# Attention front of phase 1: the ReLU half of the stick-breaking scan staged in a PSUM bank for the `u == 1` key unit

A Trainium2 kernel in raw Bass, reviewed for correctness before it was run.

## The reference

~~~python
import jax, jax.numpy as jnp
from jax import lax
import numpy as np
D_MODEL = 1024
BATCH = 1
SEQ = 1024
DEPTH = 1
MIX_WIDTH = D_MODEL
ATTN_HEADS = 8
HEAD_DIM = 64
ATTN_WIDTH = ATTN_HEADS * HEAD_DIM
CONV_WIDTH = MIX_WIDTH - ATTN_WIDTH
CONV_KERNEL = 31
IN_COLS = 3 * ATTN_WIDTH + 2 * CONV_WIDTH
Q_BLOCK = 128
PEER_HEADS = 8
PEER_KEY_DIM = 128
PEER_HALF = PEER_KEY_DIM // 2
N_KEYS = 128
N_EXPERTS = N_KEYS * N_KEYS
PEER_TOPK = 16
PEER_CHUNK = 128
EPS = 1e-6
kernel_name = "hymba_sbattn_conformer_peer"
def rms_norm(x, g):
    xf = x.astype(jnp.float32)
    y = xf * lax.rsqrt(jnp.mean(xf * xf, axis=-1, keepdims=True) + EPS)
    return (y * g.astype(jnp.float32)).astype(x.dtype)
def layer_norm(x, g, b):
    xf = x.astype(jnp.float32)
    mu = jnp.mean(xf, axis=-1, keepdims=True)
    xc = xf - mu
    var = jnp.mean(xc * xc, axis=-1, keepdims=True)
    y = xc * lax.rsqrt(var + EPS) * g.astype(jnp.float32) + b.astype(jnp.float32)
    return y.astype(x.dtype)
def stick_breaking_attention(q, k, v):
    B, H, S, hd = q.shape
    qf, kf, vf = q.astype(jnp.float32), k.astype(jnp.float32), v.astype(jnp.float32)
    scale = hd ** -0.5
    key_pos = jnp.arange(S)
    n_blocks = S // Q_BLOCK
    def block(i):
        start = i * Q_BLOCK
        qb = lax.dynamic_slice_in_dim(qf, start, Q_BLOCK, axis=2)
        z = jnp.einsum('bhqd,bhkd->bhqk', qb, kf) * scale
        q_pos = start + jnp.arange(Q_BLOCK)
        mask = key_pos[None, :] < q_pos[:, None]
        log_keep = jnp.where(mask, jax.nn.log_sigmoid(-z), 0.0)
        later = lax.cumsum(log_keep, axis=3, reverse=True) - log_keep
        att = jnp.where(mask, jnp.exp(jax.nn.log_sigmoid(z) + later), 0.0)
        return jnp.einsum('bhqk,bhkd->bhqd', att, vf)
    out = lax.map(block, jnp.arange(n_blocks))
    out = out.transpose(1, 2, 0, 3, 4).reshape(B, H, S, hd)
    return out.astype(q.dtype)
def conformer_conv(u, conv_w, conv_b, ln_g, ln_b):
    a, gate = jnp.split(u, 2, axis=-1)
    h = a * jax.nn.sigmoid(gate)
    h = lax.conv_general_dilated(
        h, conv_w[:, None, :], window_strides=(1,),
        padding=[(CONV_KERNEL - 1, 0)],
        dimension_numbers=('NWC', 'WIO', 'NWC'),
        feature_group_count=CONV_WIDTH) + conv_b
    h = layer_norm(h, ln_g, ln_b)
    return jax.nn.silu(h)
def hybrid_mixer(x, norm_g, w_in, q_norm_g, k_norm_g, attn_out_g, conv_w, conv_b,
                 conv_ln_g, conv_ln_b, w_out):
    B, S, _ = x.shape
    xn = rms_norm(x, norm_g)
    proj = jnp.einsum('bsd,de->bse', xn, w_in)
    q, k, v, c = jnp.split(proj, [ATTN_WIDTH, 2 * ATTN_WIDTH, 3 * ATTN_WIDTH], axis=-1)
    q = rms_norm(q.reshape(B, S, ATTN_HEADS, HEAD_DIM), q_norm_g).transpose(0, 2, 1, 3)
    k = rms_norm(k.reshape(B, S, ATTN_HEADS, HEAD_DIM), k_norm_g).transpose(0, 2, 1, 3)
    v = v.reshape(B, S, ATTN_HEADS, HEAD_DIM).transpose(0, 2, 1, 3)
    o_attn = stick_breaking_attention(q, k, v).transpose(0, 2, 1, 3).reshape(B, S, ATTN_WIDTH)
    o_attn = rms_norm(o_attn, attn_out_g)
    o_conv = conformer_conv(c, conv_w, conv_b, conv_ln_g, conv_ln_b)
    mixed = jnp.concatenate([o_attn, o_conv], axis=-1)
    return x + jnp.einsum('bse,ed->bsd', mixed, w_out)
def peer_ffn(xn, wq, sub_k1, sub_k2, u_tab, v_tab):
    B, S, D = xn.shape
    xt = xn.reshape(-1, PEER_CHUNK, D)
    k1 = sub_k1.astype(jnp.float32)
    k2 = sub_k2.astype(jnp.float32)
    def chunk(xc):
        qh = jnp.einsum('cd,de->ce', xc, wq).reshape(-1, PEER_HEADS, PEER_KEY_DIM).astype(jnp.float32)
        s1 = jnp.einsum('chd,hnd->chn', qh[..., :PEER_HALF], k1)
        s2 = jnp.einsum('chd,hnd->chn', qh[..., PEER_HALF:], k2)
        v1, i1 = lax.top_k(s1, PEER_TOPK)
        v2, i2 = lax.top_k(s2, PEER_TOPK)
        cand = (v1[..., :, None] + v2[..., None, :]).reshape(-1, PEER_HEADS, PEER_TOPK * PEER_TOPK)
        cidx = (i1[..., :, None] * N_KEYS + i2[..., None, :]).reshape(-1, PEER_HEADS, PEER_TOPK * PEER_TOPK)
        top_s, pos = lax.top_k(cand, PEER_TOPK)
        experts = jnp.take_along_axis(cidx, pos, axis=-1)
        gates = jax.nn.softmax(top_s, axis=-1)
        u_sel = u_tab[experts]
        act = jax.nn.gelu(jnp.einsum('chkd,cd->chk', u_sel, xc).astype(jnp.float32), approximate=False)
        w = (gates * act).astype(xc.dtype)
        v_sel = v_tab[experts]
        return jnp.einsum('chk,chkd->cd', w, v_sel)
    y = lax.map(chunk, xt)
    return y.reshape(B, S, D)
def setup_inputs(seed: int = 0) -> dict:
    key = jax.random.key(seed)
    ks = jax.random.split(key, 16)
    f32 = jnp.float32
    n = lambda k, shape, s: (jax.random.normal(k, shape, f32) * s)
    gain = lambda k, shape: 1.0 + 0.01 * jax.random.normal(k, shape, f32)
    return {
        "x": jax.random.normal(ks[0], (BATCH, SEQ, D_MODEL), f32),
        "norm_mix_g": gain(ks[1], (DEPTH, D_MODEL)),
        "w_in": n(ks[2], (DEPTH, D_MODEL, IN_COLS), D_MODEL ** -0.5),
        "q_norm_g": gain(ks[3], (DEPTH, HEAD_DIM)),
        "k_norm_g": gain(ks[4], (DEPTH, HEAD_DIM)),
        "attn_out_g": gain(ks[5], (DEPTH, ATTN_WIDTH)),
        "conv_w": n(ks[6], (DEPTH, CONV_KERNEL, CONV_WIDTH), CONV_KERNEL ** -0.5),
        "conv_b": n(ks[7], (DEPTH, CONV_WIDTH), 0.01),
        "conv_ln_g": gain(ks[8], (DEPTH, CONV_WIDTH)),
        "conv_ln_b": n(ks[9], (DEPTH, CONV_WIDTH), 0.01),
        "w_out": n(ks[10], (DEPTH, MIX_WIDTH, D_MODEL), MIX_WIDTH ** -0.5),
        "norm_ffn_g": gain(ks[11], (DEPTH, D_MODEL)),
        "peer_wq": n(ks[12], (DEPTH, D_MODEL, PEER_HEADS * PEER_KEY_DIM), D_MODEL ** -0.5),
        "peer_k1": n(ks[13], (DEPTH, PEER_HEADS, N_KEYS, PEER_HALF), PEER_HALF ** -0.5),
        "peer_k2": n(ks[14], (DEPTH, PEER_HEADS, N_KEYS, PEER_HALF), PEER_HALF ** -0.5),
        "peer_u": n(jax.random.fold_in(ks[15], 0), (DEPTH, N_EXPERTS, D_MODEL), D_MODEL ** -0.5),
        "peer_v": n(jax.random.fold_in(ks[15], 1), (DEPTH, N_EXPERTS, D_MODEL), PEER_HEADS ** -0.5),
    }
def reference(x, norm_mix_g, w_in, q_norm_g, k_norm_g, attn_out_g, conv_w, conv_b,
              conv_ln_g, conv_ln_b, w_out, norm_ffn_g, peer_wq, peer_k1, peer_k2,
              peer_u, peer_v):
    h = x
    for l in range(DEPTH):
        h = hybrid_mixer(h, norm_mix_g[l], w_in[l], q_norm_g[l], k_norm_g[l], attn_out_g[l],
                         conv_w[l], conv_b[l], conv_ln_g[l], conv_ln_b[l], w_out[l])
        h = h + peer_ffn(rms_norm(h, norm_ffn_g[l]), peer_wq[l], peer_k1[l], peer_k2[l],
                         peer_u[l], peer_v[l])
    return h
_drawn_inputs = setup_inputs
def setup_inputs(seed=0):
    import zlib
    import numpy as np
    out = dict(_drawn_inputs(seed))
    spreads = {}
    factors = {'norm_mix_g': 3.718,
     'q_norm_g': 6.516,
     'k_norm_g': 7.229,
     'attn_out_g': 23.767,
     'conv_b': 13.901,
     'conv_ln_g': 33.823,
     'conv_ln_b': 34.447,
     'norm_ffn_g': 21.361}
    for name, (base, spread) in spreads.items():
        noise = np.random.default_rng([zlib.crc32(name.encode()), seed]).standard_normal(out[name].shape)
        drawn = base * np.exp(spread * noise) if base else spread * noise
        out[name] = __import__('jax').numpy.asarray(drawn.astype(out[name].dtype))
    for name, factor in factors.items():
        out[name] = (out[name] * factor).astype(out[name].dtype)
    return out
~~~

## The kernel before

This version passed the check below.

Parts that the change does not touch are left out, as marked.

~~~python
import numpy as np
import concourse.bass as bass
from concourse import mybir
F32 = mybir.dt.float32
BF16 = mybir.dt.bfloat16
I32 = mybir.dt.int32
U32 = mybir.dt.uint32
ALU = mybir.AluOpType
ACT = mybir.ActivationFunctionType
AXX = mybir.AxisListType.X
P = 128
SEQ, D = 1024, 1024
CHUNKS = SEQ // P
KT_D = D // P
HEADS, HD = 8, 64
AW = HEADS * HD
CW = D - AW
AB = AW // P
CB = CW // P
TAPS = 31
HALO = TAPS - 1
COLS = 3 * AW + 2 * CW
BANK = 512
PH, TOPK, NKEYS = 8, 16, 128
HALF = 64
ROWS = PH * TOPK
EPS = 1e-6
NEG = -1.0e30
LOWEST = -3.0e38
RING = {"u": 6, "v": 7}
EARLY = 6 * TOPK
AHEAD = EARLY // TOPK - 1
EARLY_RING = 8
LAG = 20
SLOTS = ROWS
DIAGS = 8
SPREAD = TOPK + 1
ADD_H = (LAG + 4, LAG + 8)
FULL, STUB = 4, 4
WIDE = FULL * TOPK
CANDS = WIDE + (TOPK - FULL) * STUB
ATT0, ATT_STEP = 0, 5
ATT_SOFT, ATT_SUM, ATT_EXP = 2, 4, 5
ATT_T0, ATT_T1, ATT_USE = 6, 7, 8
ATT_END = ATT0 + ATT_STEP * (HEADS - 1) + ATT_USE
UNITS = 2 * HEADS
LEAD = 7
OWN_TAPS = 8
CONV_T, LN_STAT, LN_SCALE, CONV_BACK = (ATT_END + n for n in (-1, 0, 2, 3))
O_MEAN, O_NORM, O_T = (ATT_END + n for n in (1, 2, 3))
MIX, MIX_SLOTS = ATT_END + 6, 16
H_ADD, H_MEAN, H_NORM, H_T = (MIX + MIX_SLOTS + n for n in (0, 1, 3, 4))
QUERY, QUERY_SLOTS = H_T + 2, 18
QUERIED = (QUERY + QUERY_SLOTS // 2 + 1, QUERY + QUERY_SLOTS + 1)
SCORE = (QUERIED[0] + 1, QUERIED[0] + 2, QUERIED[1] + 1, QUERIED[1] + 2)
SEARCH = tuple(SCORE[1] + 1 + 2 * n for n in range(5)) + tuple(SCORE[3] + 1 + 2 * n for n in range(5))
CAND = SEARCH[-1] + 1
BEST = tuple(CAND + 3 + n for n in range(10))
SHIFT, SPLIT, LOOK = BEST[-1] + 1, BEST[-1] + 1, BEST[-1] + 2
LOOKS = 8
EXPERTS = LOOK + LOOKS
GATES = EXPERTS + 1
FRONT_SLOTS = GATES + 1
EARLY_TAPS = range(TAPS - OWN_TAPS)
TAP_SLOTS = ([ATT_END + 5 + n * (SEARCH[0] - ATT_END - 5) // len(EARLY_TAPS) for n in EARLY_TAPS]
             + [ATT0 + ATT_SUM + 2 + ATT_STEP * n for n in range(OWN_TAPS)])
KEY_HALVES = 2 * PH
# ... lines 68 to 91 left out
def build(nc, x, norm_mix_g, w_in, q_norm_g, k_norm_g, attn_out_g, conv_w, conv_b, conv_ln_g,
          conv_ln_b, w_out, norm_ffn_g, peer_wq, peer_k1, peer_k2, peer_u, peer_v, out):
    keep = Map(nc, nc.sbuf_base)
    ident = keep.tile("ident", [P, P], F32)
    ident_b = keep.tile("ident_b", [P, P], BF16)
    mask = keep.tile("mask", [P, P], BF16)
    kT = keep.tile("kT", [P, AB, SEQ], F32)
    vals = keep.tile("vals", [P, CHUNKS, AW], F32)
    keys_T = keep.tile("keys_T", [P, PH, NKEYS], F32)
    NVEC = KT_D + 4 * CB + 2
    vec = keep.tile("vec", [P, NVEC], F32)
    counting = keep.tile("counting", [P, TOPK, PH], BF16)
    taps = keep.tile("taps", [P, CB, TAPS], F32)
    w_kept = keep.tile("w_kept", [P, KT_D, D], F32)
    actT = keep.tile("actT", [P, KT_D, P], F32)
    qT = keep.tile("qT", [P, AB, P], F32)
    conv_in = keep.tile("conv_in", [P, CB, HALO + P], F32)
    acc = keep.tile("acc", [P, CB, P], F32)
    h_res = keep.tile("h_res", [P, D], F32)
    g_ffn = keep.tile("g_ffn", [P, D], F32)
    hn_next = keep.tile("hn_next", [P, D], F32)
    stat = keep.tile("stat", [P, 8], F32)
    gate_sum = keep.tile("gate_sum", [P, 2, PH], F32)
    experts = [keep.tile(f"experts{n}", [P, ROWS], I32) for n in range(2)]
    gates = [keep.tile(f"gates{n}", [P, ROWS], F32) for n in range(2)]
    dots = keep.tile("dots", [P, ROWS], F32)
    late = Map(nc, keep.at)
    wo_sb = late.tile("wo_sb", [P, KT_D, D], F32)
    wq_sb = late.tile("wq_sb", [P, KT_D, D], F32)
    log_keep = [late.tile(f"log_keep{n}", [P, SEQ], F32) for n in range(2)]
    relu_z = [late.tile(f"relu_z{n}", [P, SEQ], F32) for n in range(2)]
    top_v = late.tile("top_v", [P, PH, 2, TOPK], F32)
    top_i = late.tile("top_i", [P, PH, 2, TOPK], U32)
    best_v = late.tile("best_v", [P, PH, TOPK], F32)
    best_i = late.tile("best_i", [P, PH, TOPK], U32)
# ... lines 127 to 133 left out
    qT_spill = nc.dram_tensor("qT_spill", [CHUNKS, P, AW], F32, kind="Internal").ap()
    hT_spill = nc.dram_tensor("hT_spill", [P, CB, HALO + SEQ], F32, kind="Internal").ap()
    psum = nc.alloc_psum_tensor("psum", [P, 8, BANK], F32)
    S = Shared()
# ... lines 138 to 152 left out
    S.row_in = {kind: [nc.alloc_semaphore(f"{kind}_in{n}") for n in range(RING[kind])] for kind in "uv"}
    S.early_in = [nc.alloc_semaphore(f"early_in{n}") for n in range(EARLY_RING)]
    S.dotted = nc.alloc_semaphore("dotted")
    W = Scratch(log_keep[1][:, :].rearrange("p (h t) -> p h t", t=P), log_keep[0][:, 0:PH * CANDS],
                [r[:, :] for r in relu_z], top_v, top_i, best_v, best_i)
    S.q_in = nc.alloc_semaphore("q_in")
    S.c_in = nc.alloc_semaphore("c_in")
    S.wo_loaded = nc.alloc_semaphore("wo_loaded")
    S.tapped = nc.alloc_semaphore("tapped")
    S.conv_T = nc.alloc_semaphore("conv_T")
    S.bn_done = nc.alloc_semaphore("bn_done")
    S.ln_done = nc.alloc_semaphore("ln_done")
    S.ln_eps = nc.alloc_semaphore("ln_eps")
    S.ln_rooted = nc.alloc_semaphore("ln_rooted")
    S.ln_recip = nc.alloc_semaphore("ln_recip")
    S.cn_done = nc.alloc_semaphore("cn_done")
    S.cT_ready = nc.alloc_semaphore("cT_ready")
    S.swished = nc.alloc_semaphore("swished")
    S.z_ready = nc.alloc_semaphore("z_ready")
    S.abs_done = nc.alloc_semaphore("abs_done")
    S.exp_done = nc.alloc_semaphore("exp_done")
    S.ln_done1 = nc.alloc_semaphore("ln_done1")
    S.relu_done = nc.alloc_semaphore("relu_done")
    S.summed = nc.alloc_semaphore("summed")
    S.stick = nc.alloc_semaphore("stick")
    S.att_done = nc.alloc_semaphore("att_done")
    S.att_T = nc.alloc_semaphore("att_T")
    S.att_copied = nc.alloc_semaphore("att_copied")
    S.attended = nc.alloc_semaphore("attended")
    S.o_squared = nc.alloc_semaphore("o_squared")
    S.o_meaned = nc.alloc_semaphore("o_meaned")
    S.o_rooted = nc.alloc_semaphore("o_rooted")
    S.o_recip = nc.alloc_semaphore("o_recip")
    S.o_normed = nc.alloc_semaphore("o_normed")
    S.o_T = nc.alloc_semaphore("o_T")
    S.o_copied = nc.alloc_semaphore("o_copied")
    S.wq_loaded = nc.alloc_semaphore("wq_loaded")
    S.wq_first = nc.alloc_semaphore("wq_first")
    S.g_loaded = nc.alloc_semaphore("g_loaded")
    S.x_in = nc.alloc_semaphore("x_in")
    S.mixed = nc.alloc_semaphore("mixed")
    S.h_done = nc.alloc_semaphore("h_done")
    S.h_squared = nc.alloc_semaphore("h_squared")
    S.h_meaned = nc.alloc_semaphore("h_meaned")
    S.h_rooted = nc.alloc_semaphore("h_rooted")
    S.h_recip = nc.alloc_semaphore("h_recip")
    S.h_normed = nc.alloc_semaphore("h_normed")
    S.h_T = nc.alloc_semaphore("h_T")
    S.h_copied = nc.alloc_semaphore("h_copied")
    S.queried = nc.alloc_semaphore("queried")
    S.queries_copied = nc.alloc_semaphore("queries_copied")
    S.scored = nc.alloc_semaphore("scored")
    S.top8 = nc.alloc_semaphore("top8")
    S.index8 = nc.alloc_semaphore("index8")
    S.replaced = nc.alloc_semaphore("replaced")
    S.top16 = nc.alloc_semaphore("top16")
    S.index16 = nc.alloc_semaphore("index16")
    S.top_floated = nc.alloc_semaphore("top_floated")
    S.cand_done = nc.alloc_semaphore("cand_done")
    S.best8 = nc.alloc_semaphore("best8")
    S.bindex8 = nc.alloc_semaphore("bindex8")
    S.breplaced = nc.alloc_semaphore("breplaced")
    S.best16 = nc.alloc_semaphore("best16")
    S.bindex16 = nc.alloc_semaphore("bindex16")
    S.split = nc.alloc_semaphore("split")
    S.split_i = nc.alloc_semaphore("split_i")
    S.split_t = nc.alloc_semaphore("split_t")
    S.split_j = nc.alloc_semaphore("split_j")
    S.matched = nc.alloc_semaphore("matched")
    S.picked = nc.alloc_semaphore("picked")
    S.folded = nc.alloc_semaphore("folded")
    S.looked = nc.alloc_semaphore("looked")
    S.experts_done = nc.alloc_semaphore("experts_done")
    S.g_shifted = nc.alloc_semaphore("g_shifted")
    S.g_exped = nc.alloc_semaphore("g_exped")
    S.g_summed = nc.alloc_semaphore("g_summed")
    S.g_recip = nc.alloc_semaphore("g_recip")
    S.gates_done = nc.alloc_semaphore("gates_done")
    S.taken = nc.alloc_semaphore("taken")
    S.row_added = nc.alloc_semaphore("row_added")
    S.weighted = nc.alloc_semaphore("weighted")
    S.dve_passed = nc.alloc_semaphore("dve_passed")
# ... lines 235 to 242 left out
def phase0(block, nc, S, base, psum, ident, ident_b, mask, kT, vals, keys_T, w_kept, wo_sb, wq_sb, actT, qT,
# ... lines 244 to 247 left out
    GROUPS = COLS // BANK
    Q, K, V, A, G = range(GROUPS)
    ORDER = (A, G, Q, K, V)
    w_sb = m.tile("w_sb", [P, GROUPS, KT_D, BANK], F32)
    x_in = m.tile("x_in", [P, D], F32)
    xn = m.tile("xn", [P, D], F32)
    xnT = m.tile("xnT", [P, KT_D, P], F32)
    squares = m.tile("squares", [P, 2 * AW], F32)
    qn, kn = squares[:, 0:AW], squares[:, AW:]
    qT_out = m.tile("qT_out", [P, AW], F32)
    sig = m.tile("sig", [P, CW], F32)
    glu = m.tile("glu", [P, CW], F32)
    hT_out = m.tile("hT_out", [P, CB, P], F32)
    rows = m.tile("rows", [P, P], F32)
    taps_turn = Map(nc, m.at)
    taps_row = m.tile("taps_row", [TAPS, CW], F32)
    keys = S.g_ffn[:, :].rearrange("p (h a d) -> p h a d", h=PH, a=2)
    x_stat = m.tile("x_stat", [P, 4], F32)
    qk_stat = m.tile("qk_stat", [P, 4, 2 * HEADS], F32)
    soft = S.hn_next
    relu_attT = S.h_res
    bn = m.tile("first_bn", [P, 6], F32)
    ln_stat = m.tile("first_ln_stat", [P, 8], F32)
    spare = vals[:, CHUNKS - 2:, :].rearrange("p c n -> p (c n)")
    wide = m.tile("first_wide", [P, SEQ], F32)[:, :]
    W = Scratch(spare.rearrange("p (h t) -> p h t", t=P), spare[:, 0:PH * CANDS], [wide, wide],
                taps_turn.tile("first_top_v", [P, PH, 2, TOPK], F32), taps_turn.tile("first_top_i", [P, PH, 2, TOPK], U32),
                m.tile("first_best_v", [P, PH, TOPK], F32), m.tile("first_best_i", [P, PH, TOPK], U32))
    assert m.at <= nc.sbuf_usable_end
    NVEC = vec.shape[1]
    ps = [psum[:, b, :] for b in (0, 1, 4, 4, 1)]
    z_ps = psum[:, 2:4, :].rearrange("p b n -> p (b n)")
    X, Y = psum[:, 2, :], psum[:, 3, :]
# ... lines 281 to 300 left out
    NSMALL = 8
    LAST = CHUNKS - 1
# ... lines 303 to 400 left out
    def _(pe):
# ... lines 402 to 475 left out
        def first_attend():
            pe.wait_ge(S.att_copied, 2 * HEADS)
            pe.wait_ge(hT_copied, 2)
            for a in range(HEADS):
# ... lines 480 to 563 left out
    def _(act):
# ... lines 565 to 638 left out
        def first_weigh():
            act.wait_ge(S.stick, UNITS)
            nc.scalar.activation(soft[:, :], soft[:, :], ACT.Exp).then_inc(S.att_done, UNITS)
        def first_copy_weights():
            act.wait_ge(S.att_T, 2 * HEADS)
            act.wait_ge(S.summed, UNITS)
            nc.scalar.activation(relu_attT[:, :], z_ps, ACT.Copy).then_inc(S.att_copied, 2 * HEADS)
        def first_rms():
            act.wait_ge(S.attended, HEADS)
# ... lines 648 to 719 left out
    def _(dve):
        def norm_x(i):
            dve.wait_ge(x_squared, i + 1)
            if not isinstance(i, int) or i:
                dve.wait_ge(x_rooted, i)
            nc.vector.tensor_scalar(x_stat[:, 1:2], x_stat[:, 0:1], 1.0 / D, EPS, ALU.mult, ALU.add).then_inc(x_meaned, 1)
            dve.wait_ge(x_rooted, i + 1)
            if not isinstance(i, int) or i:
# ... lines 728 to 731 left out
        def norm_qk(i):
# ... lines 733 to 740 left out
            nc.vector.tensor_scalar(qk_stat[:, 1, 0:HEADS], qk_stat[:, 0, 0:HEADS], 1.0, HD * EPS,
                                    ALU.mult, ALU.add).then_inc(qk_meaned, 1)
            nc.vector.tensor_scalar(qk_stat[:, 1, HEADS:], qk_stat[:, 0, HEADS:], 1.0 / HD, EPS,
                                    ALU.mult, ALU.add).then_inc(qk_meaned, 1)
        def scale_qk(i):
            dve.wait_ge(qk_rooted, i + 1)
# ... lines 747 to 750 left out
            for n, (g, to, done, used) in enumerate(((Q, qn, q_normed, qT_ready), (K, kn, k_normed, kT_ready))):
                if not isinstance(i, int) or i:
                    dve.wait_ge(used, i)
                nc.vector.tensor_tensor(to[:, :].rearrange("p (h d) -> p h d", d=HD),
                                        ps[g].rearrange("p (h d) -> p h d", d=HD),
                                        spread(qk_stat[:, 3, n * HEADS:], [[1, HEADS], [0, HD]]),
                                        ALU.mult).then_inc(done, 1)
        def glu_(i):
            dve.wait_ge(gated, i + 1)
# ... lines 760 to 763 left out
        def first_accumulate():
            dve.wait_ge(S.ln_done1, UNITS)
            dve.wait_ge(S.relu_done, UNITS)
            for a in range(HEADS):
                back = slice((a + 1) * P - 1, a * P - 1 if a else None, -1)
                nc.vector.tensor_tensor_scan(soft[:, back], soft[:, back], relu_attT[:, back], 0.0,
                                             ALU.add, ALU.add).then_inc(S.summed, 2)
            dve.wait_ge(S.summed, UNITS)
            nc.vector.tensor_tensor(soft[:, :], z_ps, soft[:, :], ALU.subtract).then_inc(S.stick, UNITS)
        def first_norm_o():
            dve.wait_ge(S.o_squared, 1)
            nc.vector.tensor_scalar(S.stat[:, 1:2], S.stat[:, 0:1], 1.0 / AW, EPS, ALU.mult, ALU.add).then_inc(S.o_meaned, 1)
            dve.wait_ge(S.o_rooted, 1)
            nc.vector.reciprocal(S.stat[:, 3:4], S.stat[:, 2:3]).then_inc(S.o_recip, 1)
            dve.wait_ge(S.o_recip, 1)
            nc.vector.tensor_scalar(o_norm, tC, S.stat[:, 3:4], None, ALU.mult).then_inc(S.o_normed, 1)
        def first_convolve(f, t):
# ... lines 781 to 788 left out
            for c in range(CB):
                if t == 0:
                    nc.vector.tensor_scalar(acc[:, c, :], conv_in[:, c, 0:P], taps[:, c, 0:1],
                                            b_conv[:, c:c + 1], ALU.mult, ALU.add).then_inc(S.tapped, 1)
                else:
                    nc.vector.scalar_tensor_tensor(out=acc[:, c, :], in0=conv_in[:, c, t:t + P],
                                                   scalar=taps[:, c, t:t + 1], in1=acc[:, c, :],
                                                   op0=ALU.mult, op1=ALU.add).then_inc(S.tapped, 1)
        def convolve_first(f, lo, hi):
            for t in range(lo, hi):
                first_convolve(f, t)
        def first_ln():
# ... lines 801 to 804 left out
            dve.wait_ge(S.ln_done, 1)
            nc.vector.tensor_scalar(ln_stat[:, 2:3], ln_stat[:, 1:2], 1.0, EPS, ALU.mult, ALU.add).then_inc(S.ln_eps, 1)
            dve.wait_ge(S.ln_rooted, 1)
            nc.vector.reciprocal(ln_stat[:, 4:5], ln_stat[:, 3:4]).then_inc(S.ln_recip, 1)
            dve.wait_ge(S.ln_recip, 1)
            nc.vector.tensor_scalar(cn, X, ln_stat[:, 0:1], ln_stat[:, 4:5],
                                    ALU.subtract, ALU.mult).then_inc(S.cn_done, 1)
        (add_residual, mean_h, norm_h, search_keys, add_candidates, search_candidates, shift_gates,
         split_positions, look_up, number_experts, finish_gates) = vector_front(nc, dve, S, W, (z_ps, z_ps), None)
        def hn_go_live():
            dve.wait_ge(S.h_normed, 1)
            nc.vector.tensor_copy(hn, S.hn_next[:, :]).then_inc(S.taken, 1)
        def dot_early(lo, hi):
            for e in range(lo, hi):
                if e == 0:
# ... lines 820 to 890 left out
def tensor_front(nc, pe, S, W, z, wo_sb, wq_sb):
    def mix(f, n):
        if n == 0:
            pe.wait_ge(S.stick, UNITS * (f + 1))
            pe.wait_ge(S.o_copied, AB * (f + 1))
            pe.wait_ge(S.swished, CB * (f + 1))
# ... lines 897 to 927 left out
    def score_keys(f, pair):
# ... lines 929 to 936 left out
        for h in (2 * pair, 2 * pair + 1):
            for half in range(2):
                at, rows = half * BANK + h % 4 * NKEYS, slice(half * HALF, (half + 1) * HALF)
                last = nc.tensor.matmul(bank[:, at:at + NKEYS], W.queries[rows, h, :], S.keys_T[rows, h, :],
                                        start=True, stop=True)
# ... lines 942 to 972 left out
def vector_front(nc, dve, S, W, z, rows_through):
# ... lines 974 to 980 left out
    def add_residual(f):
        dve.wait_ge(S.mixed, f + 1)
        dve.wait_ge(S.x_in, 16 * (f + 1))
        nc.vector.tensor_tensor(S.h_res[:, :], z[0], S.h_res[:, :], ALU.add).then_inc(S.h_done, 1)
    def mean_h(f):
        dve.wait_ge(S.h_squared, f + 1)
        if later(f):
            dve.wait_ge(S.h_rooted, f)
        nc.vector.tensor_scalar(S.stat[:, 5:6], S.stat[:, 4:5], 1.0 / D, EPS, ALU.mult, ALU.add).then_inc(S.h_meaned, 1)
    def norm_h(f):
        dve.wait_ge(S.h_rooted, f + 1)
# ... lines 992 to 1031 left out
    BY_RANK = [[PH, TOPK], [1, PH]]
    OF_HEADS = [[1, TOPK], [TOPK, PH]]
    def add_candidates(f, n):
# ... lines 1035 to 1041 left out
        nc.vector.tensor_tensor(
            spread(cand[:, 0, at:], [[CANDS, PH], [cols, rows], [1, cols]]),
            spread(W.top_v[:, 0, 0, first:], [[2 * TOPK, PH], [1, rows], [0, cols]]),
            spread(W.top_v[:, 0, 1, :], [[2 * TOPK, PH], [0, rows], [1, cols]]), ALU.add).then_inc(S.cand_done, 1)
    def search_candidates(f, n):
        stage, part = n // 2, n % 2
# ... lines 1048 to 1068 left out
    def shift_gates(f):
# ... lines 1070 to 1072 left out
        nc.vector.tensor_tensor(S.gates[f % 2][:, :].rearrange("p (h k) -> p h k", k=TOPK), W.best_v[:, :, :],
                                spread(W.best_v[:, 0, 0:1], [[TOPK, PH], [0, TOPK]]), ALU.subtract).then_inc(S.g_shifted, 1)
    def split_positions(f):
        dve.wait_ge(S.bindex16, PH * (f + 1))
# ... lines 1077 to 1080 left out
        nc.vector.scalar_tensor_tensor(out=spread(part_i, BY_RANK), in0=spread(by_four, OF_HEADS),
                                       scalar=float(WIDE // STUB - FULL), in1=spread(by_sixteen, OF_HEADS),
                                       op0=ALU.subtract, op1=ALU.max).then_inc(S.split_i, 1)
        dve.wait_ge(S.split_i, f + 1)
        nc.vector.tensor_scalar(capped, part_i, float(FULL), float(TOPK - STUB), ALU.min, ALU.mult).then_inc(S.split_t, 1)
        dve.wait_ge(S.split_t, 2 * f + 1)
        nc.vector.scalar_tensor_tensor(out=offset, in0=part_i, scalar=float(STUB), in1=capped,
                                       op0=ALU.mult, op1=ALU.add).then_inc(S.split_t, 1)
        dve.wait_ge(S.split_t, 2 * (f + 1))
        nc.vector.tensor_tensor(spread(part_j, BY_RANK), spread(pos, OF_HEADS), spread(offset, BY_RANK),
                                ALU.subtract).then_inc(S.split_j, 1)
    def grid(half):
        return W.wide[half].bitcast(BF16)
    EVERY_SOURCE = [[ROWS, TOPK], [PH, TOPK], [1, PH]]
    OF_SOURCE = [[PH, TOPK], [0, TOPK], [1, PH]]
# ... lines 1096 to 1110 left out
    def fold(f, half, n):
# ... lines 1112 to 1117 left out
        if n < 3:
            nc.vector.tensor_tensor(g[:, 0:width], g[:, 0:width], g[:, width:2 * width], ALU.add).then_inc(S.folded, 1)
        else:
            nc.vector.tensor_tensor(looks[:, half * ROWS:(half + 1) * ROWS], g[:, 0:width], g[:, width:2 * width],
                                    ALU.add).then_inc(S.looked, 1)
    def look_up(f, n):
        half, step = n // 4, n % 4
# ... lines 1125 to 1134 left out
    def number_experts(f):
# ... lines 1136 to 1138 left out
        nc.vector.scalar_tensor_tensor(out=spread(S.experts[f % 2][:, :], OF_HEADS), in0=spread(looks, BY_RANK),
                                       scalar=float(NKEYS), in1=spread(looks[:, ROWS:], BY_RANK),
                                       op0=ALU.mult, op1=ALU.add).then_inc(S.experts_done, 1)
    def finish_gates(f):
        g = S.gates[f % 2][:, :].rearrange("p (h k) -> p h k", k=TOPK)
# ... lines 1144 to 1151 left out
def phase1(block, nc, S, W, base, psum, ident, ident_b, mask, kT, vals, keys_T, w_kept, wo_sb, wq_sb, actT, qT,
# ... lines 1153 to 1155 left out
    ring_v = m.tile("ring_v", [P, RING["v"] - 1, D], F32)
    slots = {"u": [w_kept[:, n, :] for n in range(RING["u"])],
             "v": [ring_v[:, n, :] for n in range(RING["v"] - 1)] + [w_kept[:, KT_D - 1, :]]}
    diag = m.tile("diag", [P, DIAGS, P], F32)
    small = Map(nc, m.at)
    bn = small.tile("bn", [P, 6], F32)
    ln_stat = small.tile("ln_stat", [P, 8], F32)
    dots = S.dots
    geld = small.tile("geld", [P, ROWS], F32)
    weights = small.tile("weights", [P, ROWS], F32)
    assert small.at <= nc.sbuf_usable_end
    o_norm = S.log_keep[0][:, 0:AW]
    cn = S.hn_next[:, 0:CW]
    y_out = S.hn_next
# ... lines 1170 to 1172 left out
    z_ps = psum[:, 4:6, :].rearrange("p b n -> p (b n)")
    t_ps, o_ps = psum[:, 6, :], psum[:, 7, :]
    w_ps = psum[:, 6:8, :].rearrange("p b n -> p (b n)")
    sem = nc.alloc_semaphore
    y_stored = sem("y_stored")
    TAP_OPS = TAPS * CB
# ... lines 1179 to 1184 left out
    FIRST, TAIL = 0, CHUNKS - 1
    CAUGHT = ROWS - LAG
    first_at = {4 + e * (SLOTS - 5) // CAUGHT: e for e in range(CAUGHT)}
    SIDE = ([row_of(FIRST, e) for e in range(CAUGHT) if e % 3 == 2]
            + [row_of(TAIL, e) for e in range(ROWS - LAG, ROWS) if e % 4 == 3])
    FIRST_SIDES = len([n for n in SIDE if n < ROWS])
# ... lines 1191 to 1215 left out
            return (FIRST, first_at[s + LAG - SPREAD]) if s + LAG - SPREAD in first_at else None
        return (c, s - SPREAD) if s >= SPREAD else (c - 1, s - SPREAD + ROWS)
    def heads_ended(c, s):
        if c == FIRST:
            h = AHEAD + s // (2 * TOPK)
            return [h] if s % (2 * TOPK) == 0 and h < PH - 1 else []
        return [s // TOPK - 1] if s and s % TOPK == 0 else []
    def units_of(f):
        keys = (f + 1) * P
        return ((0, BANK, keys), (1, 0, BANK)) if keys > BANK else ((1, 0, keys),)
    def bounds(f, u):
        return {n: (lo, hi) for n, lo, hi in units_of(f)}[u]
    def z_of(f, a, u):
        lo, hi = bounds(f, u)
        return z_bank[u if f >= 4 else a % 2][:, 0:hi - lo]
    def counts(f):
        return 1 if f >= 4 else 2
    def over_chunks(step):
        step(None, 0)
        for f in range(1, CHUNKS):
            step(f - 1, f)
        step(CHUNKS - 1, None)
    @block.sync
    def _(sp):
        def load_front(f):
            if later(f):
                if f > 1:
                    sp.wait_ge(S.z_ready, UNITS * f)
                    sp.dma_start(qT[:, :, :].rearrange("p b t -> p (b t)"),
                                 qT_spill[f]).then_inc(S.q_in, 16)
                    sp.wait_ge(S.tapped, TAP_OPS * f)
# ... lines 1247 to 1296 left out
    def _(pe):
        mix, transpose_h, query, score_keys = tensor_front(nc, pe, S, W, (z_ps, w_ps), wo_sb, wq_sb)
        def scores(f, a, u):
            lo_key, hi_key = bounds(f, u)
            z = z_of(f, a, u)
            if a == 0:
                pe.wait_ge(S.q_in, 16 * f)
# ... lines 1304 to 1306 left out
            elif f >= 4:
                pe.wait_ge(S.stick, UNITS * f + 2 * (a - 1) + u + 1)
            else:
                pe.wait_ge(S.stick, UNITS * f + 2 * (a - 1))
            lo = HD * (a % 2)
            own = f * P - lo_key
            has_own = own < hi_key - lo_key
            last = nc.tensor.matmul(z, qT[lo:lo + HD, a // 2, :], kT[lo:lo + HD, a // 2, lo_key:hi_key],
                                    start=True, stop=not has_own)
            if has_own:
                last = nc.tensor.matmul(z[:, own:own + P], ident_b[:, :], mask[:, :], start=False, stop=True)
            last.then_inc(S.z_ready, counts(f))
        def transpose_weights(f, a, u):
            done = UNITS * f + 2 * a + u + 1
            pe.wait_ge(S.att_done, done)
            if a or (u and f >= 4):
                pe.wait_ge(S.att_copied, done - counts(f))
            else:
                pe.wait_ge(S.o_copied, AB * f)
            lo, hi = bounds(f, u)
            for s in range(lo, hi, P):
                last = nc.tensor.transpose(t_ps[:, s - lo:s - lo + P], S.relu_z[a % 2][:, s:s + P], ident[:, :])
            last.then_inc(S.att_T, counts(f))
        def attend(f, a):
            if a == 0:
                pe.wait_ge(S.o_normed, f)
            order = [(u, b) for u, lo, hi in units_of(f) for b in range(lo // P, hi // P)]
            for n, (u, b) in enumerate(order):
                pe.wait_ge(S.att_copied, UNITS * f + 2 * a + u + 1)
                last = nc.tensor.matmul(o_ps[:, a * HD:(a + 1) * HD], S.attT[:, b, :],
                                        vals[:, b, a * HD:(a + 1) * HD], start=n == 0, stop=n == len(order) - 1)
            last.then_inc(S.attended, 1)
        def transpose_conv(f):
            pe.wait_ge(S.tapped, TAP_OPS * (f + 1))
            pe.wait_ge(S.stick, UNITS * (f + 1))
            for c in range(CB):
                last = nc.tensor.transpose(z_bank[0][:, c * P:(c + 1) * P], acc[:, c, :], ident[:, :])
# ... lines 1344 to 1350 left out
        def transpose_o(f):
            pe.wait_ge(S.o_normed, f + 1)
            pe.wait_ge(S.att_copied, UNITS * (f + 1))
            for b in range(AB):
                last = nc.tensor.transpose(t_ps[:, b * P:(b + 1) * P], o_norm[:, b * P:(b + 1) * P], ident[:, :])
            last.then_inc(S.o_T, 1)
        def add_h(c, j):
# ... lines 1358 to 1410 left out
                    if v is not None and not in_side(*v):
                        add_row(*v)
                    if s in ADD_H:
                        add_h(c, ADD_H.index(s))
                front_slot(f, s)
        pe.wait_ge(S.kT_copied, CHUNKS)
        over_chunks(step)
        for e in range(ROWS - LAG, ROWS):
            if not in_side(TAIL, e):
                add_row(TAIL, e)
    @block.scalar
    def _(act):
        square_h, root_h, copy_h, copy_queries, exp_gates = scalar_front(nc, act, S, W, (z_ps, w_ps))
        def soften(f, a, u):
            lo, hi = bounds(f, u)
            z, l, r = z_of(f, a, u), S.log_keep[a % 2][:, lo:hi], S.relu_z[a % 2][:, lo:hi]
            done = UNITS * f + 2 * a + u + 1
            act.wait_ge(S.z_ready, done)
            if a >= 2:
                act.wait_ge(S.att_T, UNITS * f + 2 * (a - 1))
                act.wait_ge(S.stick, UNITS * f + 2 * (a - 1))
            else:
                act.wait_ge(S.looked, 2 * f)
                act.wait_ge(S.bindex16, PH * f)
            nc.scalar.activation(l, z, ACT.Abs).then_inc(S.abs_done, counts(f))
            nc.scalar.activation(r, z, ACT.Relu).then_inc(S.relu_done, counts(f))
            act.wait_ge(S.abs_done, done)
            nc.scalar.activation(l, l, ACT.Exp, scale=-1.0).then_inc(S.exp_done, counts(f))
            act.wait_ge(S.exp_done, done)
            nc.scalar.activation(l, l, ACT.Ln, bias=1.0).then_inc(S.ln_done1, counts(f))
        def weigh(f, a, u):
            lo, hi = bounds(f, u)
            act.wait_ge(S.stick, UNITS * f + 2 * a + u + 1)
            r = S.relu_z[a % 2][:, lo:hi]
            nc.scalar.activation(r, r, ACT.Exp).then_inc(S.att_done, counts(f))
        def copy_weights(f, a, u):
            lo, hi = bounds(f, u)
            if u == 0 or f < 4:
                act.wait_ge(S.attended, HEADS * f + a)
                if a == 0:
                    act.wait_ge(S.experts_done, f)
            act.wait_ge(S.att_T, UNITS * f + 2 * a + u + 1)
            nc.scalar.activation(S.attT[:, lo // P:hi // P, :],
                                 t_ps[:, 0:hi - lo].rearrange("p (b t) -> p b t", t=P),
                                 ACT.Copy).then_inc(S.att_copied, counts(f))
        def square_o(f):
            act.wait_ge(S.attended, HEADS * (f + 1))
# ... lines 1458 to 1466 left out
        def copy_o(f):
# ... lines 1468 to 1470 left out
            for b in range(AB):
                nc.scalar.activation(actT[:, b, :], t_ps[:, b * P:(b + 1) * P], ACT.Copy,
                                     scale=g_attn[:, b:b + 1]).then_inc(S.o_copied, 1)
        def root_ln(f):
# ... lines 1475 to 1498 left out
        def copy_y(c):
            act.wait_ge(S.taken, c + 2)
            for j in range(2):
                at = slice(j * BANK, (j + 1) * BANK)
                if j == 0:
                    act.wait_ge(half_added, c + 1)
# ... lines 1505 to 1561 left out
                    nc.scalar.preload_act_table_set("natural_log_exp_and_others")
                front_slot(f, s)
        for h in range(AHEAD):
            gelu(FIRST, h)
        over_chunks(step)
        gelu(CHUNKS - 1, PH - 1)
        for e in range(ROWS - SPREAD, ROWS):
            if not in_side(TAIL, e):
                spread_weight(TAIL, e)
    @block.vector
    def _(dve):
        (add_residual, mean_h, norm_h, search_keys, add_candidates, search_candidates, shift_gates,
         split_positions, look_up, number_experts, finish_gates) = vector_front(nc, dve, S, W, (z_ps, w_ps), pe_rows)
        def accumulate(f, a, u):
            lo, hi = bounds(f, u)
            l, r, done = S.log_keep[a % 2], S.relu_z[a % 2], UNITS * f + 2 * a + u + 1
            dve.wait_ge(S.ln_done1, done)
            dve.wait_ge(S.relu_done, done)
            back = slice(hi - 1, lo - 1 if lo else None, -1)
            carry = 0.0
            if u and f >= 4:
                dve.wait_ge(S.summed, done - 1)
                carry = l[:, hi:hi + 1]
            nc.vector.tensor_tensor_scan(l[:, back], l[:, back], r[:, back], carry, ALU.add, ALU.add).then_inc(S.summed, counts(f))
            dve.wait_ge(S.summed, done)
            nc.vector.tensor_tensor(r[:, lo:hi], z_of(f, a, u), l[:, lo:hi], ALU.subtract).then_inc(S.stick, counts(f))
        def mean_o(f):
            dve.wait_ge(S.o_squared, f + 1)
            if later(f):
                dve.wait_ge(S.o_rooted, f)
            nc.vector.tensor_scalar(S.stat[:, 1:2], S.stat[:, 0:1], 1.0 / AW, EPS, ALU.mult, ALU.add).then_inc(S.o_meaned, 1)
        def norm_o(f):
            dve.wait_ge(S.o_rooted, f + 1)
            if later(f):
                dve.wait_ge(S.o_normed, f)
            nc.vector.reciprocal(S.stat[:, 3:4], S.stat[:, 2:3]).then_inc(S.o_recip, 1)
            dve.wait_ge(S.o_recip, f + 1)
            nc.vector.tensor_scalar(o_norm, o_ps, S.stat[:, 3:4], None, ALU.mult).then_inc(S.o_normed, 1)
        def convolve(f, t):
            if t == 0:
                dve.wait_ge(S.c_in, 16 * f)
# ... lines 1603 to 1606 left out
            for c in range(CB):
                if t == 0:
                    nc.vector.tensor_scalar(acc[:, c, :], conv_in[:, c, 0:P], taps[:, c, 0:1],
                                            b_conv[:, c:c + 1], ALU.mult, ALU.add).then_inc(S.tapped, 1)
                else:
                    nc.vector.scalar_tensor_tensor(out=acc[:, c, :], in0=conv_in[:, c, t:t + P],
                                                   scalar=taps[:, c, t:t + 1], in1=acc[:, c, :],
                                                   op0=ALU.mult, op1=ALU.add).then_inc(S.tapped, 1)
        def ln_stats(f):
            dve.wait_ge(S.conv_T, f + 1)
# ... lines 1617 to 1624 left out
            if later(f):
                dve.wait_ge(S.ln_rooted, f)
            nc.vector.tensor_scalar(ln_stat[:, 2:3], ln_stat[:, 1:2], 1.0, EPS, ALU.mult, ALU.add).then_inc(S.ln_eps, 1)
        def ln_scale(f):
            dve.wait_ge(S.ln_rooted, f + 1)
# ... lines 1630 to 1635 left out
            nc.vector.tensor_scalar(cn, z_bank[0], ln_stat[:, 0:1], ln_stat[:, 4:5],
                                    ALU.subtract, ALU.mult).then_inc(S.cn_done, 1)
        def hn_go_live(c):
            dve.wait_ge(S.h_normed, c + 1)
# ... lines 1640 to 1642 left out
        def dot_row(c, e):
# ... lines 1644 to 1650 left out
            nc.vector.tensor_tensor_reduce(out=row, in0=row, in1=hn,
                                           scale=1.0, scalar=0.0, op0=ALU.mult, op1=ALU.add,
                                           accum_out=dots[:, e:e + 1]).then_inc(dotted, 1)
        def weigh_rows(c, h):
# ... lines 1655 to 1657 left out
            if later(c):
                dve.wait_ge(diagonal, pe_rows(row_of(c - 1, (h + 1) * TOPK) - 1))
            at = slice(h * TOPK, (h + 1) * TOPK)
            nc.vector.tensor_tensor(weights[:, at], geld[:, at], S.gates[c % 2][:, at], ALU.mult).then_inc(weighted, 1)
        def add_row_aside(n):
# ... lines 1663 to 1669 left out
            else:
                nc.vector.scalar_tensor_tensor(out=y_side, in0=row, scalar=weights[:, e:e + 1],
                                               in1=y_side, op0=ALU.mult, op1=ALU.add).then_inc(side_added, 1)
        def end_first_y():
            dve.wait_ge(S.taken, FIRST + 2)
            dve.wait_ge(side_added, FIRST_SIDES)
            for j in range(2):
                at = slice(j * BANK, (j + 1) * BANK)
                if j == 0:
                    dve.wait_ge(half_added, FIRST + 1)
                else:
                    dve.wait_ge(row_added, pe_rows(ROWS - 1))
                nc.vector.tensor_tensor(y_out[:, at], y_ps[:, at], y_side[:, at], ALU.add).then_inc(y_copied, 1)
        def end_y():
            dve.wait_ge(row_added, pe_rows(CHUNKS * ROWS - 1))
            dve.wait_ge(side_added, len(SIDE))
            dve.wait_ge(y_stored, 16 * (CHUNKS - 1))
            nc.vector.tensor_tensor(y_out[:, :], y_ps, y_side, ALU.add).then_inc(y_copied, 2)
        def front(f, s):
            a, after = divmod(s - ATT0 - ATT_SUM, ATT_STEP)
# ... lines 1690 to 1767 left out
_INS = ["x", "norm_mix_g", "w_in", "q_norm_g", "k_norm_g", "attn_out_g", "conv_w", "conv_b", "conv_ln_g",
        "conv_ln_b", "w_out", "norm_ffn_g", "peer_wq", "peer_k1", "peer_k2", "peer_u", "peer_v"]
def kernel(**inputs):
# ... lines 1771 to 1774 left out
    for name in _INS:
        a = np.ascontiguousarray(inputs[name])
        arrays[f"in_{name}"] = a
        args.append(nc.dram_tensor(f"in_{name}", a.shape, mybir.dt.from_np(a.dtype), kind="ExternalInput").ap())
    args.append(nc.dram_tensor("out_0", [1, SEQ, D], F32, kind="ExternalOutput").ap())
# ... lines 1780 to 1783 left out
~~~

## The change

The change moves the ReLU of the attention scores for the `u == 1` unit out of the SBUF tile `relu_z` and into PSUM bank 6 (`t_ps`), which is idle between two heads' weight transposes. The scan reads it there, and the subtraction that follows writes its result straight into `relu_z`, where the exponential and the transposes already look for it. Two waits share the bank among its users: the transposes wait until the head's scan has finished, and the ReLU waits until the previous head's transposed weights have been copied out. The other unit keeps its SBUF path.

~~~diff
--- before.py
+++ after.py
@@ -1227,8 +1227,11 @@
         return {n: (lo, hi) for n, lo, hi in units_of(f)}[u]
     def z_of(f, a, u):
         lo, hi = bounds(f, u)
         return z_bank[u if f >= 4 else a % 2][:, 0:hi - lo]
+    def relu_of(f, a, u):
+        lo, hi = bounds(f, u)
+        return t_ps[:, 0:hi - lo] if u else S.relu_z[a % 2][:, lo:hi]
     def counts(f):
         return 1 if f >= 4 else 2
     def over_chunks(step):
         step(None, 0)
@@ -1318,8 +1321,9 @@
             last.then_inc(S.z_ready, counts(f))
         def transpose_weights(f, a, u):
             done = UNITS * f + 2 * a + u + 1
             pe.wait_ge(S.att_done, done)
+            pe.wait_ge(S.summed, UNITS * f + 2 * (a + 1))
             if a or (u and f >= 4):
                 pe.wait_ge(S.att_copied, done - counts(f))
             else:
                 pe.wait_ge(S.o_copied, AB * f)
@@ -1422,9 +1426,9 @@
     def _(act):
         square_h, root_h, copy_h, copy_queries, exp_gates = scalar_front(nc, act, S, W, (z_ps, w_ps))
         def soften(f, a, u):
             lo, hi = bounds(f, u)
-            z, l, r = z_of(f, a, u), S.log_keep[a % 2][:, lo:hi], S.relu_z[a % 2][:, lo:hi]
+            z, l, r = z_of(f, a, u), S.log_keep[a % 2][:, lo:hi], relu_of(f, a, u)
             done = UNITS * f + 2 * a + u + 1
             act.wait_ge(S.z_ready, done)
             if a >= 2:
                 act.wait_ge(S.att_T, UNITS * f + 2 * (a - 1))
@@ -1432,8 +1436,10 @@
             else:
                 act.wait_ge(S.looked, 2 * f)
                 act.wait_ge(S.bindex16, PH * f)
             nc.scalar.activation(l, z, ACT.Abs).then_inc(S.abs_done, counts(f))
+            if u and a:
+                act.wait_ge(S.att_copied, UNITS * f + 2 * a)
             nc.scalar.activation(r, z, ACT.Relu).then_inc(S.relu_done, counts(f))
             act.wait_ge(S.abs_done, done)
             nc.scalar.activation(l, l, ACT.Exp, scale=-1.0).then_inc(S.exp_done, counts(f))
             act.wait_ge(S.exp_done, done)
@@ -1573,19 +1579,20 @@
         (add_residual, mean_h, norm_h, search_keys, add_candidates, search_candidates, shift_gates,
          split_positions, look_up, number_experts, finish_gates) = vector_front(nc, dve, S, W, (z_ps, w_ps), pe_rows)
         def accumulate(f, a, u):
             lo, hi = bounds(f, u)
-            l, r, done = S.log_keep[a % 2], S.relu_z[a % 2], UNITS * f + 2 * a + u + 1
+            l, r, done = S.log_keep[a % 2], relu_of(f, a, u), UNITS * f + 2 * a + u + 1
             dve.wait_ge(S.ln_done1, done)
             dve.wait_ge(S.relu_done, done)
             back = slice(hi - 1, lo - 1 if lo else None, -1)
+            r_back = slice(hi - lo - 1, None, -1)
             carry = 0.0
             if u and f >= 4:
                 dve.wait_ge(S.summed, done - 1)
                 carry = l[:, hi:hi + 1]
-            nc.vector.tensor_tensor_scan(l[:, back], l[:, back], r[:, back], carry, ALU.add, ALU.add).then_inc(S.summed, counts(f))
+            nc.vector.tensor_tensor_scan(l[:, back], l[:, back], r[:, r_back], carry, ALU.add, ALU.add).then_inc(S.summed, counts(f))
             dve.wait_ge(S.summed, done)
-            nc.vector.tensor_tensor(r[:, lo:hi], z_of(f, a, u), l[:, lo:hi], ALU.subtract).then_inc(S.stick, counts(f))
+            nc.vector.tensor_tensor(S.relu_z[a % 2][:, lo:hi], z_of(f, a, u), l[:, lo:hi], ALU.subtract).then_inc(S.stick, counts(f))
         def mean_o(f):
             dve.wait_ge(S.o_squared, f + 1)
             if later(f):
                 dve.wait_ge(S.o_rooted, f)
~~~

## The check

The check is the build for the chip, then a run in the instruction-level simulator with its race detector on. The run must end, and the outputs must be finite and agree with the reference within bounds. The ways it can end:

A. it passes
B. a data race: two accesses to the same memory (SBUF, PSUM or DRAM) that nothing orders, a PSUM bank conflict among them
C. a semaphore race: a wait that different increments can meet, or an increment or clear that is not ordered with a wait and can change what the wait sees
D. deadlock or hang: instructions wait on each other for ever, whether the build finds the cycle, the simulator stops, or the run times out
E. NaN or inf turns up in an output or on the way
F. wrong values: finite, but they differ from the reference by more than the check allows
G. a read of memory that was never written or still holds another tile's data, or an access out of bounds
H. the build refuses the kernel: no space, an operand or instruction that the hardware rules do not allow, or a check of the builder such as low-precision accumulation
I. the chip stops the program with an error

## The review, before the run

**Bank 6 within a chunk.** The bank now has four uses per head: ReLU write (ACT), scan read (DVE), transposes (PE), copy out (ACT).
- ReLU to scan: `dve.wait_ge(S.relu_done, done)`.
- Scan to transposes: `pe.wait_ge(S.summed, UNITS * f + 2 * (a + 1))`. For f >= 4 each scan adds 1, so the wait covers both units of head a. For f < 4 the single unit adds 2 and reaches the same value. The wait precedes the u=0 transposes too, which would otherwise overwrite the u=1 ReLU.
- Transposes to copy: `S.att_T`, as before.
- Copy to next ReLU: `act.wait_ge(S.att_copied, UNITS * f + 2 * a)` is exactly the count after head a-1's last copy, under both increments.

Phase 0 leaves `summed` and `att_copied` at UNITS (8 increments of 2; one of `2 * HEADS`), so the base for f=1 is right.

**Head 0, where the new ACT wait is skipped.** Earlier users of bank 6 are `transpose_o`/`copy_o` and the `w_ps` work of front f-1. `soften` for a < 2 waits `S.looked, 2 * f` and `S.bindex16, PH * f`. These end a chain from `o_copied` through mix, queries, scores and the searches that read those scores. For f=1, phase 0's last projections might also use the bank. PE waits `S.kT_copied, CHUNKS` before its scores, and ACT waits `z_ready`. The visible DVE functions of phase 0 hold no transpose copy, so those copies appear to be on ACT itself.

**`relu_z`.** For u=1 its first writer is now DVE. The old readers are head a-2's transposes. ACT waits `att_T >= UNITS * f + 2 * (a - 1)` before Abs, and DVE waits ACT's `ln_done1`, so the order carries over. For a < 2 the scratch users are covered by `looked` in the same way. `weigh` still waits `stick` and reads the SBUF tile that the subtraction wrote.

**Indices.** `relu_of` returns a view of length hi-lo, and `r_back = slice(hi - lo - 1, None, -1)` reverses all of it, matching `back` on `l`. At f=4, u=0, lo=512 and hi=640: `back` runs 639 to 512 and `r_back` runs 127 to 0. The u=1 width is at most 512 fp32, one bank.

**Operand rules.** The scan has one PSUM input (`r`) and one SBUF input. The subtraction has one PSUM input (`z_of`). Both stay within the single-PSUM-input limit that the Trainium skill's PSUM page gives for VectorE. The ACT write is fp32, which is allowed. Each element read was written by the ReLU just before. Values are unchanged, so numerics are not at risk.

**Least trusted place.** The new ACT wait is on a semaphore that ACT itself raises in `copy_weights`. If the ACT stream placed `soften(f, a, 1)` before `copy_weights(f, a-1, 1)`, it would hang. The ACT slot dispatcher is not shown. By the constants, `ATT_T1 = 7` with step 5 puts the copy of head a-1 at slot 5a+2. `ATT_SOFT = 2` puts unit 1's soften at 5a+3 if units take successive slots. DVE's `divmod(s - ATT0 - ATT_SUM, ATT_STEP)` and the taps at `ATT_SUM + 2` point to that layout. The copy then comes one slot earlier.

The new PE wait makes no cycle under this layout. Head a's scan of unit 1 (slot 5a+5) needs soften at 5a+3 and scores from about 5a+1, all before the transposes at 5a+6.

Chances: A 78%, B 7%, C 1%, D 9%, E 0.5%, F 1.5%, G 1%, H 2%, I 0%.

Forecast: A

## The result

The version passed the check. It also gave the right result on a Trainium2 chip.

## Which parts matter

Each of these was run through the same check:

- the change without its part at lines 1322 to 1322 (from `if a or (u and f >= 4):`) of the kernel before: failed with a data race ("PsumBankConflict: PSUM bank conflict (core 0): PE WRITE(psum) and the earlier DVE READ(psum) both use PSUM bank 6, partitions 0-31, and nothing orders them: the earlier instruction is DVE instruction #2324 and engine PE is only synchronized with DVE instructions through #2323. Two engines may not access one 2048-byte PSUM bank within the same 32-partition quadrant at the same time, reads included and whether or not their bytes overlap (here partitions 0-127 on DVE and 0-127 on PE): the bank is one single-ported RAM per partition and the hardware does not")
- the change without its part at lines 1436 to 1436 (from `nc.scalar.activation(r, z, ACT.Relu).then_inc(S.relu_done, counts(f))`) of the kernel before: failed with a data race ("RaceCondition: Single-core race (core 0) / WRITE(psum) without proper synchronization with prior op READ(psum) which is Activation instruction #180, but this WRITE is only synchronized with Activation instructions through #179. / Prior Instruction I-18910 : ACT Activation out=[dt.float32@actT_59_set:[[1024, 128], [1, 256]]] in=[dt.float32@psum_set+3072:[[4096, 128], [1, 256]], 0, 1, 0] func=ActivationFunctionType.Copy  update:S[att_copied]+=2")
- the change without its part at lines 1581 to 1587 (from `carry = 0.0`) of the kernel before: was refused by the build ("IndexError: slice (Some(639), Some(511), Some(-1)) for dimension 1 is out of range for negative step /   line 1766, in step: front_slot(f, s) /   line 1748, in front_slot: front(f + 1, s + LEAD - SLOTS)")

## Why

The riskiest place is PSUM bank 6, which now serves four steps per head. ACT writes the ReLU, DVE's scan reads it, PE overwrites it with transposes, and ACT copies the transposes out.

**Scan before transposes.** For f >= 4 a head has two units, and `transpose_weights` for u=0 otherwise waits for u=0's own `att_done` and for earlier copies (`att_copied` or, for head 0, `o_copied`). The first wait leads back through `stick` to u=0's subtraction, the second to work before this head. Neither asks for u=1's scan, which reads bank 6. The line `pe.wait_ge(S.summed, UNITS * f + 2 * (a + 1))` asks for both scans of head a.

- The counts agree. Phase 0 leaves `summed` at 8 × 2 = 16 = UNITS. Each later head adds 1 + 1 for f >= 4, or 2 for f < 4.
- Without this wait the run failed with a bank conflict on bank 6: PE's write against DVE instruction #2324, with PE ordered only through #2323.
- By the code, f < 4 did not need the wait. There `att_done` for the single unit already follows that unit's scan, through `stick`. A wait of `2 * a + u + 1` would have been the easy slip: for u=0 it is met before the second scan. That slip was not run.

**Copy-out before the next ReLU.** `act.wait_ge(S.att_copied, UNITS * f + 2 * a)` is the count after head a-1's last copy. Both the copy and the ReLU are ACT instructions, so program order might look sufficient. It is not for this check: without the wait the run failed, the ReLU's write being unordered with Activation #180.

- That copy reads at `psum_set+3072`, which is 6 × 512, so bank 6. It is 256 wide and adds 2 to `att_copied`. A width of (f + 1) × 128 = 256 means f=1.
- The text names neither the head nor the writing instruction. That the write is the ReLU follows from which wait was left out.
- The message calls the copy the prior op. For that pair, then, the copy precedes the ReLU in ACT's order, and a wait on ACT's own semaphore cannot hang there.

**Indexing.** `relu_of` returns a view that starts at 0, while `l` is still indexed by absolute key. With that part left out, the build refused `slice (Some(639), Some(511), Some(-1))`. That is `back` at f=4, u=0: lo=512, hi=640, applied to a view of 128 columns. For u=1, lo is 0 and `back` would fit, so only the SBUF unit exposes the slip. `r_back` runs 127 to 0 there.

**Destination of the subtraction.** `weigh` and the transposes still read `S.relu_z`, so the subtraction must name that tile rather than `r`. The same left-out part held this line, and the build stopped at the slice first, so the destination by itself was not run.

**Head 0.** `if u and a:` skips the new ACT wait for a=0. The full version passed, so something orders bank 6 from the previous chunk. `S.looked, 2 * f`, `S.bindex16, PH * f` and the wait on `S.z_ready` are visible candidates. Removing any of them was not run, and the evidence does not settle which edge does the work, nor which edge covers the step from phase 0 to f=1.

**No cycle.** On PE, head a's scores must be issued before head a's transposes, and on ACT head a-1's copy must precede the ReLU in head a's `soften` for u=1, which in turn must precede head a's own copies. The dispatchers are not printed. That the run ended shows the order holds.

## On a chip

The result states that this version also gave the right output on a Trainium2 chip, so the values of that run are not in question. The Trainium skill's PSUM page says overlapping accesses to one bank and quadrant by two engines raise an error and are not arbitrated. An unordered pair that happens not to overlap in time gives no such sign, so a right result on a chip is weaker evidence of ordering than the waits and the race detector's pass.

## The review in hindsight

The review forecast A and was right. The deciding step was "The wait precedes the u=0 transposes too, which would otherwise overwrite the u=1 ReLU", backed by counting `summed` under both increments. The run without that wait failed on exactly this bank.

Its least trusted place, the order of copy and `soften` on ACT, was worked out from the slot constants as copy first. The race message, which lists the copy as the prior op, agrees for the pair it reports. The index check at f=4, u=0 (639 to 512 against 127 to 0) used the very range, 639 to 512, that the build refused when the old slice was applied to the new view.

One step was weaker than it looked. For head 0 at f=1 it closed part of the question with "those copies appear to be on ACT itself". The run without the `att_copied` wait shows that being on ACT does not order an ACT write after an ACT read for this detector. That remark by itself names no semaphore edge. The forecast did not depend on it alone, since the review also cited the waits on `kT_copied` and `z_ready`.

## What to carry to other kernels

When a value is moved into a PSUM bank that already has users, list every use of the bank in a round and find a semaphore edge for each neighbouring pair on different engines, and a wait or an explicit drain for a pair of ACT instructions of which one writes: the run without the `att_copied` wait failed between two ACT instructions. Where a head has two units, check that the wait before the first unit's overwrite covers the second unit's read. When a tile is replaced by a view that starts at 0, test each slice at a trip where the old start is not 0.
